# A change to a kernel

A Trainium2 kernel in Tile. Each change is traced through the code before it is run; then its result is given, and at the end why.

## The inputs

From the reference program:

~~~python
D_MODEL = 1024
BATCH = 1
SEQ = 256
DEPTH = 1
PLE_DIM = 256
HEAD_DIM = 64
D_MIX = D_MODEL
SB_HEADS = D_MIX // 2 // HEAD_DIM
RET_HEADS = D_MIX // 2 // HEAD_DIM
SB_WIDTH = SB_HEADS * HEAD_DIM
RET_WIDTH = RET_HEADS * HEAD_DIM
D_IN = 3 * SB_WIDTH + 4 * RET_WIDTH
Q_BLOCK = 128
RET_CHUNK = 128
ROPE_BASE = 10000.0
N_EXPERTS = 32
TOP_K = 4
D_EXPERT = D_MODEL
SWIGLU_LIMIT = 7.0
SWIGLU_ALPHA = 1.702
MOE_BLOCK = 128
EPS = 1e-6
GRID_W = 64
N_Q_HEADS = 8
N_KV_HEADS = 2
Q_PER_KV = N_Q_HEADS // N_KV_HEADS
ATTN_WIDTH = N_Q_HEADS * HEAD_DIM
KV_WIDTH = N_KV_HEADS * HEAD_DIM
ROPE_THETA = 10000.0
AXIAL_DIM = HEAD_DIM // 2
SSD_D_INNER = D_MODEL
SSD_HEADDIM = 64
SSD_HEADS = SSD_D_INNER // SSD_HEADDIM
SSD_GROUPS = 2
SSD_HEADS_PER_GROUP = SSD_HEADS // SSD_GROUPS
SSD_STATE = 128
CONV_K = 5
CHUNK = 128
CONV_CH = SSD_D_INNER + 2 * SSD_GROUPS * SSD_STATE
N_BRANCH = 2
D_FF = ((8 * D_MODEL // 3 + 255) // 256) * 256
D_IN_PROJ = sum(IN_SPLITS)
def setup_inputs(seed=0):
    out = dict(first_inputs(seed))
    for name, value in second_inputs(seed + 1).items():
        if name != "x":
            out[name + "_2"] = value
    return out
def setup_inputs(seed=0):
    import zlib
    import numpy as np
    out = dict(_drawn_inputs(seed))
    spreads = {}
    factors = {'sb_q_gain': 2.984,
     'b_up_gate': 4.549,
     'b_down': 5.169,
     'g_ple_norm': 8.0,
     'q_norm_2': 8.0,
     'k_norm_2': 8.0,
     'conv_b_2': 2.752}
    for name, (base, spread) in spreads.items():
        noise = np.random.default_rng([zlib.crc32(name.encode()), seed]).standard_normal(out[name].shape)
        drawn = base * np.exp(spread * noise) if base else spread * noise
        out[name] = __import__('jax').numpy.asarray(drawn.astype(out[name].dtype))
    for name, factor in factors.items():
        out[name] = (out[name] * factor).astype(out[name].dtype)
    return out
~~~

## The kernel

This version passes the check below. Parts that the changes do not touch are left out, as marked.

~~~python
import math
from contextlib import ExitStack
import numpy as np
import concourse.bass as bass
import concourse.tile as tile
from concourse import mybir
from concourse.masks import make_identity
F32 = mybir.dt.float32
F32R = mybir.dt.float32r
I32 = mybir.dt.int32
AF = mybir.ActivationFunctionType
ALU = mybir.AluOpType
AX = mybir.AxisListType
PSUM = bass.MemoryType.PSUM
P = 128
D = 1024
T = 256
EPS = 1e-6
NEG = -1e30
SLOTS = 64
CAP = 64
G = 4
# ... lines 23 to 30 left out
RING3 = 5
CW, CB, GMIX, GFFN, GPLE, G1PRE, G2PRE, GSSD, GNG, GNB = 0, 60, 72, 80, 88, 96, 104, 112, 120, 124
def f32(ap):
    return ap.bitcast(F32)
def half(n):
    return slice(n * 512, n * 512 + 512)
def blk(b):
    return slice(b * P, b * P + P)
# ... lines 39 to 41 left out
def weave(steps, pieces, per=1):
# ... lines 43 to 61 left out
        return self.ts[self.i][i]
class Net:
    def __init__(self, tc, a, out, ctx):
        self.tc, self.nc, self.a, self.out, self.ctx = tc, tc.nc, a, out, ctx
        e = ctx.enter_context
        self.cp = e(tc.tile_pool(name="const", bufs=1))
        self.rings = [e(tc.tile_pool(name="ring", bufs=5))]
# ... lines 69 to 74 stand in the diff
        self.splits()
        self.sm = e(tc.tile_pool(name="small", bufs=2))
    def pool(self, es, name, bufs=1, **kw):
        return es.enter_context(self.tc.tile_pool(name=name, bufs=bufs, reuse_waits="tile", **kw))
    def splits(self):
        self.wsp = self.pool(self.right, "wsplit", 3, side="right")
    def raw(self):
        self.turn += 1
# ... lines 83 to 88 stand in the diff
    def oldest(self):
        last = [(i, p) for p in self.rings for i in [j for j, q in enumerate(self.used) if q is p][-5:]]
        return [(p, "raw") for _, p in sorted(last, key=lambda t: t[0])]
    def rows_of(self, w, n):
        raw = self.raw().rearrange("p a f -> p (a f)").rearrange("p (c f) -> p c f", c=n)
        self.nc.sync.dma_start(raw, w.rearrange("(c p) f -> p c f", p=P))
        return raw
    def chunk(self, parts):
        raw = self.raw()
        o = 0
        for w in parts:
            rows, n = w.shape
            self.nc.sync.dma_start(raw[:, :rows // P, o:o + n], w.rearrange("(c p) f -> p c f", p=P))
            o += n
        return raw
    def split(self, raw, c, n=512, kc=2):
        hi = self.wsp.tile([P, 2, 512], F32R, name="whi")
        lo = self.wsp.tile([P, 2, 512], F32R, name="wlo")
        self.hilo(hi[:, :kc, :n], lo[:, :kc, :n], raw[:, c:c + kc, :n])
        return hi, lo
    def hilo(self, hi, lo, src):
        a = self.nc.scalar.copy(hi, src)
        b = self.nc.vector.tensor_tensor(lo, src, f32(hi), op=ALU.subtract)
        self.last = (a.ins, b.ins)
# ... lines 113 to 121 left out
        for ins in self.pin:
            es.enter_context(self.tc.issue_after(ins))
        return self.r, (raws, units)
    def lin(self, xh, xl, w, pool, ps, k0=0, nk=None, tag="lin", done=None, pre=(), last=None):
# ... lines 126 to 132 left out
        for c0 in range(0, kn, 4):
            kc = min(4, kn - c0)
            raw = pre[0][c0 // 4] if pre and c0 // 4 < len(pre[0]) else self.chunk([w[c0 * P:(c0 + kc) * P]])
# ... lines 136 to 157 left out
    def lin_t(self, xh, xl, parts, pool, tag="lin", done=None, pre=()):
        nc = self.nc
        nk = parts[0].shape[0] // P
        ps = [pool.tile([P, 2, T], F32, name=f"pt_{tag}", tag=tag) for _ in range(2)]
        for c0 in range(0, nk, 4):
            raw = pre[0][c0 // 4] if pre and c0 // 4 < len(pre[0]) else self.chunk([w[c0 * P:c0 * P + 512] for w in parts])
            for c1 in (0, 2):
                hi, lo = pre[1].pop(0) if pre and pre[1] else self.split(raw, c1)
                for c in range(2):
                    k = c0 + c1 + c
                    for j in range(4):
                        o = ps[j // 2][:, j % 2, :]
                        cs = blk(j)
# ... lines 171 to 182 left out
        ps = [p.tile([P, 4, P], F32, name=f"tr_{t}", tag=t) for p, t in pools]
# ... lines 184 to 201 left out
        self.last, self.pin = (i.ins, j.ins), pin
# ... lines 203 to 206 left out
    def rstd(self, ss, n, dim, name="rs", dst=None):
# ... lines 208 to 210 left out
    def rms(self, x, dst=None, ss=None):
        nc = self.nc
        if ss is None:
            ss = self.squares(x, 0, self.sm.tile([P, 2, 2], F32, name="ss4"))
# ... lines 215 to 217 left out
        return self.rstd(s2, 2, D, dst=dst)
# ... lines 219 to 240 left out
    def start(self):
        nc, cp, a = self.nc, self.cp, self.a
        nc.scalar.preload_act_table_set("natural_log_exp_and_others")
        self.xt = cp.tile([P, 2, D], F32, name="xt")
# ... lines 245 to 256 left out
        self.ident = cp.tile([P, P], F32, name="ident")
# ... lines 258 to 264 left out
        self.junk = cp.tile([P, 512], F32, name="junk")
        self.gc = cp.tile([P, P], F32, name="gc")
        return g8
    def columns(self, g8, pool, tag):
        ps = pool.tile([P, 8], F32, name="pvec8", tag=tag)
        self.nc.tensor.transpose(ps, g8, self.ident[:8, :8])
        self.nc.vector.tensor_copy(self.gc[:, GMIX:GMIX + 8], ps)
    def small_loads(self, pool):
# ... lines 273 to 285 left out
        self.wr = cp.tile([P, 8, 32], F32, name="wr")
# ... lines 287 to 295 left out
    def dma_start(self, out, in_):
        self.later.append(lambda: self.nc.sync.dma_start(out, in_))
    def more_columns(self, pool, tag):
        ps = pool.tile([P, P], F32, name="pvec", tag=tag)
# ... lines 300 to 303 left out
        self.nc.gpsimd.tensor_tensor(self.wr, self.wr, g, op=ALU.mult)
# ... lines 305 to 309 left out
        nc.gpsimd.iota(pi, pattern=[[0, 1]], base=0, channel_multiplier=1)
# ... lines 311 to 348 left out
    def mixer(self, g8):
        nc, a, tc, xt = self.nc, self.a, self.tc, self.xt
        with ExitStack() as es:
            p1 = self.pool(es, "mixA")
            p2 = self.pool(es, "mixB", 2)
            pl = self.pool(es, "pslin", 4, space=PSUM)
# ... lines 355 to 357 left out
            xh = self.big.tile([P, 8, T], F32R, name="xh", tag="g0")
            xl = self.big.tile([P, 8, T], F32R, name="xl", tag="g1")
# ... lines 360 to 374 left out
            def rope_tables():
# ... lines 376 to 379 left out
                for n in ("ret_q", "ret_k"):
# ... lines 381 to 383 left out
                    for b in range(2):
                        for hf in range(2):
                            s = slice(hf * 32, hf * 32 + 32)
                            o = slice((1 - hf) * 32, (1 - hf) * 32 + 32)
# ... lines 388 to 401 left out
                nc.gpsimd.memset(bones, 0.0)
                for h in range(2):
                    nc.gpsimd.memset(bones[h * 64:h * 64 + 64, h * 64:h * 64 + 64], 1.0 / 64)
                K.update(bones=bones, ntri=ntri, nones=nones)
            def decays():
                dif_i = p2.tile([P, T], I32, name="dif_i", tag="gy2")
                nc.gpsimd.iota(dif_i, pattern=[[1, T]], base=0, channel_multiplier=-1)
# ... lines 409 to 415 stand in the diff
                K["dec"] = dec
            def group(col, done, **kw):
                return self.lin(xh, xl, w[:, half(col)], pl, [], done=done, **kw)
            def heads(rope_n, name, gc=None):
                q_ = []
                o = "qk".index(name[0]) * 4
                qT = turned["ab".index(name[1])][:, o:o + 4]
                def done(ps):
                    for b in range(2):
                        q = p2.tile([P, 8, 64], F32, name="hq", bufs=4)
                        nc.scalar.activation(q.rearrange("p h d -> p (h d)"), ps[b], AF.Copy, scale=r1[:, b:b + 1])
                        sq = p2.tile([P, 8, 64], F32, name="hsq")
                        nc.scalar.activation(sq.rearrange("p h d -> p (h d)"), ps[b], AF.Square, scale=r1[:, b:b + 1])
                        ss = self.sm.tile([P, 8], F32, name="hss")
                        nc.vector.tensor_reduce(ss, sq, AX.X, ALU.add)
                        r = self.rstd(ss, 8, 64, "h")
                        nc.vector.tensor_tensor(q, q, r.unsqueeze(2).to_broadcast([P, 8, 64]), op=ALU.mult)
                        if rope_n:
                            rc, rs = rope[rope_n]
                            sw = p2.tile([P, 8, 64], F32, name="hsq")
                            for hf in range(2):
                                s = slice(hf * 32, hf * 32 + 32)
                                o = slice((1 - hf) * 32, (1 - hf) * 32 + 32)
                                nc.vector.tensor_tensor(sw[:, :, s], q[:, :, o], rs[:, b, s].unsqueeze(1).to_broadcast([P, 8, 32]), op=ALU.mult)
                            nc.vector.tensor_tensor(q, q, rc[:, b, :].unsqueeze(1).to_broadcast([P, 8, 64]), op=ALU.mult)
                            nc.vector.tensor_tensor(q, q, sw, op=ALU.add)
                        q_.append(q)
                def turn():
                    for b in range(2):
                        pt = pm.tile([P, 4, P], F32, name="pt", tag="m")
                        for c in range(4):
                            nc.tensor.transpose(pt[:, c, :], q_[b][:, 2 * c:2 * c + 2, :].rearrange("p h d -> p (h d)"), self.ident)
                        if gc is not None:
                            nc.scalar.activation(qT[:, :, blk(b)], pt, AF.Copy, scale=gc())
# ... lines 450 to 457 stand in the diff
                        if centre:
                            h = v[:, b, :].rearrange("p (h d) -> p h d", d=64)
                            m = self.sm.tile([P, 8], F32, name="hss")
                            nc.vector.tensor_reduce(m, h, AX.X, ALU.add)
                            nc.vector.scalar_tensor_tensor(h, m.unsqueeze(2).to_broadcast([P, 8, 64]), -1.0 / 64, h, ALU.mult, ALU.add)
                return v, done
            def scores(kT, qT, h):
                hs = slice((h % 2) * 64, (h % 2) * 64 + 64)
                z = pm.tile([P, 512], F32, name="z", tag="m")
                nc.tensor.matmul(z[:, 0:256], kT[hs, h // 2, 0:P], qT[hs, h // 2, :], start=True, stop=True)
                nc.tensor.matmul(z[:, 256:384], kT[hs, h // 2, P:T], qT[hs, h // 2, P:T], start=False, stop=True, skip_group_check=True)
                return z
            def values(v, wt, h, py):
                o = slice((h % 2) * 64, (h % 2) * 64 + 64)
                nc.tensor.matmul(py[o, :], v[:, 0, h * 64:h * 64 + 64], wt[:, 0:256], start=True, stop=False)
# ... lines 473 to 482 stand in the diff
                    g = p2.tile([P, 512], F32, name="hq", bufs=4)
                    nc.scalar.activation(g, ps[b], AF.Copy, scale=r1[:, b:b + 1])
                    e = p2.tile([P, 512], F32, name="hsq")
                    nc.scalar.activation(e, g, AF.Abs)
                    nc.scalar.activation(e, e, AF.Exp, scale=-1.0)
                    nc.scalar.activation(e, e, AF.Ln, bias=1.0)
                    nc.vector.scalar_tensor_tensor(e, g, 0.0, e, ALU.min, ALU.subtract)
                    nc.scalar.activation(e, e, AF.Exp)
                    nc.vector.tensor_tensor(rg[:, b, :], g, e, op=ALU.mult)
            S = {}
# ... lines 493 to 495 left out
            def stick1(h):
# ... lines 497 to 499 left out
                nc.scalar.activation(sp, sp, AF.Exp, scale=-1.0)
# ... lines 501 to 504 left out
            def stick2(h):
# ... lines 506 to 510 left out
                wt = p2.tile([P, 384], F32, name="wt", bufs=4)
# ... lines 512 to 514 left out
            def stick3(h):
                if h % 2 == 0:
                    S["py"] = py_.tile([P, T], F32, name="py", tag="y")
# ... lines 518 to 526 left out
            def ret1(h):
                dec = K["dec"]
                z = scores(kb, qb, h)
                wt = p2.tile([P, 384], F32, name="wt", bufs=4)
# ... lines 531 to 535 left out
                    R["py", h // 2] = pm.tile([P, T], F32, name="py", tag="m")
# ... lines 537 to 548 left out
                nc.vector.tensor_tensor(y, R["py", c], R["y2", c], op=ALU.mult)
                nc.vector.tensor_scalar(y, y, self.gc[:, GNG + c:GNG + c + 1], self.gc[:, GNB + c:GNB + c + 1], ALU.mult, ALU.add)
                R["y", c] = y
            def gate_turn(i):
                pg = pl.tile([P, 2, T], F32, name="pg", tag="lin")
# ... lines 554 to 573 left out
            po = [[], []]
# ... lines 575 to 578 left out
            def add(n, ps):
                for b in range(2):
                    nc.vector.tensor_tensor(xt[:, b, half(n)], xt[:, b, half(n)], ps[b], op=ALU.add)
                if n == 0:
                    self.turn_half(0, pm, "m")
# ... lines 584 to 593 left out
            weave([group(0, qa_done, pre=pre), group(1, ka_done, pre=(self.raws, [])), group(2, va_done), group(3, qb_done), group(4, kb_done),
                   group(5, vb_done), group(6, rg_done), wout(0)], pieces, per=20)
            with ExitStack() as e1:
                for i, _ in enumerate(wout(1, add)):
                    if i == 1:
                        e1.enter_context(tc.issue_after(self.mm))
    def moe(self, stop=None):
        nc, a, tc, xt = self.nc, self.a, self.tc, self.xt
# ... lines 602 to 673 stand in the diff
                            nc.tensor.matmul(ps[j][q * 64:q * 64 + 64], xst[:, k, i], raw[:, half(2 * q + j)], start=k == 0, stop=k == 7, skip_group_check=True)
                u = b1.tile([P, 2, 512], F32, name="u")
                nc.scalar.copy(u[:, 0], ps[0])
                nc.vector.tensor_copy(u[:, 1], ps[1])
# ... lines 678 to 684 stand in the diff
                        nc.tensor.transpose(ph[:, c].rearrange("p q s -> p (q s)"), u[:, j, blk(c)], self.ident)
                    h = b2.tile([P, 4, 2, SLOTS], F32, name="h")
                    o = ex * 4 + j
                    nc.vector.tensor_tensor(h, ph, bT[:, :, o:o + 3:2].unsqueeze(3).to_broadcast([P, 4, 2, SLOTS]), op=ALU.add)
                    gl, li = h[:, :, 0], h[:, :, 1]
                    nc.vector.tensor_scalar(gl, gl, 7.0, None, ALU.min)
                    sg = b2.tile([P, 4, SLOTS], F32, name="sg")
                    nc.scalar.activation(sg, gl, AF.Sigmoid, scale=1.702)
                    nc.vector.tensor_scalar(li, li, 7.0, -7.0, ALU.min, ALU.max)
                    nc.vector.scalar_tensor_tensor(li, li, 1.0, gl, ALU.add, ALU.mult)
                    nc.vector.tensor_tensor(hT[:, 4 * j:4 * j + 4], sg, li, op=ALU.mult)
                H[ex] = hT
            def down(ex):
                hT = H.pop(ex)
                py = p_y.tile([P, 512], F32, name="py", tag="y")
                for k in range(8):
                    if k % 2 == 0:
                        raw = self.rows_of(a["w_down"][0, ex][k * P:k * P + 256], 2)
                    for n in range(2):
                        nc.tensor.matmul(py[n * 64:n * 64 + 64], hT[:, k], raw[:, k % 2, half(n)], start=k == 0, stop=k == 7, skip_group_check=True)
                if ex % 2 == 0:
                    Y[ex // 2] = b1.tile([P, 2, 512], F32, name="yy")
# ... lines 707 to 720 stand in the diff
                        pool, tag = (p_y, "y") if last and n else (p_m, "m")
                        po = pool.tile([P, 512], F32, name="po", tag=tag)
# ... lines 723 to 752 stand in the diff
                    if g + 1 < NG:
                        if i == 0:
                            select(g + 1)
# ... lines 756 to 768 stand in the diff
            self.right.close()
# ... lines 770 to 800 stand in the diff
            gm = b1.tile([P, 2, 32], F32, name="gm", tag="S0")
# ... lines 802 to 835 stand in the diff
                    nc.vector.tensor_tensor(ha[:, f], ha[:, f], v[0], op=ALU.mult)
                    nc.vector.tensor_scalar(v[1], v[1], -7.0, 1.0, ALU.max, ALU.add)
                    nc.vector.tensor_tensor(ha[:, f], ha[:, f], v[1], op=ALU.mult)
                for n in range(2):
# ... lines 840 to 869 stand in the diff
                nc.gpsimd.memset(iota[:, CAP:], -5.0)
            ustr = b2.tile([P, P], F32, name="ustr", tag="sg")
# ... lines 872 to 893 stand in the diff
            wide = lambda t: t.to_broadcast([P, 2, 32])
            for b in range(2):
                nc.vector.scalar_tensor_tensor(lg[:, b], pr[:, b], r[:, b:b + 1], self.brow, ALU.mult, ALU.add)
                nc.vector.max(m8[:, b], lg[:, b])
            nc.vector.tensor_tensor(eq, lg, wide(m8[:, :, 3:4]), op=ALU.is_equal)
            nc.vector.tensor_tensor(gt, lg, wide(m8[:, :, 3:4]), op=ALU.is_gt)
            flat = lambda t: t.rearrange("p b e -> p (b e)")
            nc.vector.tensor_tensor_scan(flat(cs), flat(keep), flat(eq), 0.0, ALU.mult, ALU.add)
# ... lines 902 to 917 stand in the diff
            for b in range(2):
                nc.scalar.activation(ex[:, b], lg[:, b], AF.Exp, bias=nm[:, b:b + 1])
            nc.vector.tensor_tensor(ex, ex, sel, op=ALU.mult)
# ... lines 921 to 932 stand in the diff
            nc.vector.tensor_reduce(mr, ps, AX.X, ALU.max)
            nc.vector.tensor_scalar(flag, mr, float(CAP + 1), None, ALU.is_ge)
        yield
# ... lines 936 to 943 stand in the diff
                gt = p2.tile([P, 512], F32, name="gt", tag="hT")
                s = xt[:, b, half(n)]
                nc.scalar.activation(gt, ps[b], AF.Sigmoid, scale=r[:, b:b + 1])
                nc.vector.tensor_tensor(gt, gt, self.pj[:, b, half(n)], op=ALU.mult)
                nc.vector.tensor_tensor(s, s, gt, op=ALU.add)
        with ExitStack() as es:
            r, pre = self.ahead_of(es, [w[:, half(0)]], lambda f: self.feat(xt, GPLE, xh, xl, pm, between=f),
                                   lambda: self.rms(xt, p1.tile([P, 2], F32, name="rple", tag="rple")))
            for n, (pool, tag) in enumerate(pw):
                run(self.lin(xh, xl, w[:, half(n)], pool, [], tag=tag, done=lambda ps, n=n: done(n, ps), pre=() if n else pre))
    def broadcast_rows(self, r, pool, p2, pm, name, tag="m"):
        nc = self.nc
        dg = p2.tile([P, 2, P], F32, name="diag", tag="t1", bufs=4)
        for b in range(2):
            nc.vector.tensor_scalar(dg[:, b], self.ident, r[:, b:b + 1], None, ALU.mult)
        ps = pm.tile([P, T], F32, name="prow", tag=tag)
# ... lines 960 to 962 left out
        nc.scalar.copy(R, ps)
# ... lines 964 to 968 left out
    def post_norm(self, grow, tiles):
        nc, xt = self.nc, self.xt
        ss = self.sm.tile([P, 2, 2], F32, name="ss4")
# ... lines 972 to 989 left out
    def mixer2(self):
        nc, a, tc, xt = self.nc, self.a, self.tc, self.xt
        with ExitStack() as es:
# ... lines 993 to 998 left out
            ident, ones = self.ident, self.ones
            K = {}
            xh = p1.tile([P, 8, T], F32R, name="xh", tag="xh")
            xl = p1.tile([P, 8, T], F32R, name="xl", tag="xl")
            ss = self.squares(xt, 0, self.sm.tile([P, 2, 2], F32, name="ss4"))
# ... lines 1004 to 1012 left out
            def constants():
# ... lines 1014 to 1023 left out
                at = p1.tile([64, 4, P], F32R, name="at")
# ... lines 1025 to 1032 left out
                sel = p1.tile([64, 16, 64], F32R, name="sel")
# ... lines 1034 to 1040 left out
            def rope_tables():
                for n in ("q", "k"):
# ... lines 1043 to 1045 left out
                    for b in range(2):
                        cs = self.cos[:, b, 32:64].rearrange("p (a f) -> p a f", a=2)
# ... lines 1048 to 1103 left out
            def dt_lin():
                ps = pw.tile([P, 512], F32, name="ps_dt", tag="lin")
                for c0 in (0, 4):
                    raw = self.chunk([w[c0 * P:c0 * P + 512, 3328:3360]])
# ... lines 1108 to 1170 left out
            Q = {}
# ... lines 1172 to 1183 left out
            def qk_heads(name, n, b):
                q, sq = Q[name, b]
                ss = self.sm.tile([P, n], F32, name=f"hs{n}")
# ... lines 1187 to 1212 left out
                        nc.tensor.transpose(pt[:, c, blk(b)], Q["k2", b][:, c].rearrange("p i d -> p (i d)"), ident)
                nc.scalar.copy(kT, pt)
            y = p1.tile([P, 8, T], F32, name="y")
            E, EB, ST = {}, {}, {}
# ... lines 1217 to 1228 left out
            def decay(h):
                gg = h // 8
                pr = pm.tile([P, 2, 2, P], F32, name="pr", tag="m")
# ... lines 1232 to 1246 left out
                    nc.tensor.matmul(pe, K["sel"][:, h:h + 2].rearrange("p i e -> p (i e)"),
                                     K["at"][:, 1:3].rearrange("p c l -> p (c l)"), start=True, stop=True)
# ... lines 1249 to 1254 left out
                py = py_.tile([P, 2, T], F32, name="py", tag="y")
# ... lines 1256 to 1268 left out
            def scores(h):
# ... lines 1270 to 1277 left out
                pr = p2.tile([P, 2, T], F32, name="prob", tag="E", bufs=4)
# ... lines 1279 to 1286 left out
            def probs(h):
                pr = Q.pop(("p", h))
# ... lines 1289 to 1292 left out
                pT = p2.tile([P, 2, T], F32, name="pT", tag="E", bufs=4)
                nc.scalar.copy(pT, pt)
                Q["pT", h] = pT
            def attend(h):
                i, c, kv = h % 2, h // 2, h // 4
                if i == 0:
                    Q["po"] = pm.tile([P, T], F32, name="pov", tag="m")
# ... lines 1300 to 1312 left out
            gates = p1.tile([P, 16, T], F32, name="gates")
# ... lines 1314 to 1321 left out
            Y = []
# ... lines 1323 to 1328 left out
                sg = p2.tile([P, T], F32, name="sg", tag="t1", bufs=4)
# ... lines 1330 to 1405 left out
    def ffn2(self, out=None):
        nc, a, xt = self.nc, self.a, self.xt
        F = 2816
        with ExitStack() as es:
# ... lines 1410 to 1413 left out
            xh = p1.tile([P, 8, T], F32R, name="xh")
            xl = p1.tile([P, 8, T], F32R, name="xl")
# ... lines 1416 to 1420 left out
            K = {}
# ... lines 1422 to 1441 left out
def program(tc, a, out, stop=None, start=None):
    with ExitStack() as ctx:
# ... lines 1444 to 1446 left out
        with tc.tile_pool(name="ring2", bufs=5) as ring2, tc.tile_pool(name="big", bufs=1) as big:
# ... lines 1448 to 1451 left out
            else:
                with tc.tile_pool(name="trig", bufs=1) as tp, tc.tile_pool(name="trigp", bufs=1, space=PSUM) as pp:
# ... lines 1454 to 1498 left out
~~~

## The check

Each version is built for the chip and then run in the instruction-level simulator with its race detector on. The run must end, and the outputs must be finite and agree with the reference within bounds. A version can fail by a data race, a semaphore race, a deadlock, NaN or inf, wrong values, a read of memory that it has not written, or a refusal by the build. The simulator fills memory that was never written with NaN and refuses most reads of bytes that still belong to an earlier tile. Tile gives a tile its slot at its first write; tiles of one tag take their slots in the order in which the code first writes them, while other ready work may be reordered; a deadlock over slots is found when the kernel is built.

## Change 1, to the kernel above

~~~diff
--- before.py
+++ after.py
@@ -69,6 +69,7 @@
         self.turn = 0
         self.order = []
         self.used = []
+        self.retire = None
         self.rT = self.ss = None
         self.later = []
         self.right = ctx.enter_context(ExitStack())
@@ -83,6 +84,8 @@
         for f in self.later[:6]:
             f()
         self.later = self.later[6:]
+        if self.retire and self.order[0][1] == "g0":
+            self.retire()
         pool, tag = self.order.pop(0) if self.order else (self.rings[self.turn % len(self.rings)], "raw")
         self.used.append(pool)
         return pool.tile([P, 4, 512], F32, name="raw", tag=tag)
@@ -409,7 +412,7 @@
                 dif = p2.tile([P, T], F32, name="dif", tag="gy", bufs=4)
                 nc.gpsimd.tensor_copy(dif, dif_i)
                 nc.gpsimd.affine_select(dif, dif, pattern=[[1, T]], compare_op=ALU.is_ge, fill=-NEG, base=0, channel_multiplier=-1)
-                dec = p1.tile([P, 8, T], F32, name="dec")
+                dec = self.big.tile([P, 8, T], F32, name="dec", tag="g4")
                 lg = np.log(np.float32(1.0) - np.float32(2.0) ** (np.float32(-5.0) - np.arange(8, dtype=np.float32)))
                 for h in range(8):
                     nc.scalar.activation(dec[:, h, :], dif, AF.Exp, scale=float(lg[h]))
@@ -450,8 +453,9 @@
                         else:
                             nc.scalar.copy(qT[:, :, blk(b)], pt)
                 return qT, done, turn
-            def plain(name, centre=False):
-                v = p1.tile([P, 2, 512], F32, name=f"v_{name}")
+            vs = self.big.tile([P, 2, 2, 512], F32, name="vs", tag="g5")
+            def plain(i, centre=False):
+                v = vs[:, i]
                 def done(ps):
                     for b in range(2):
                         nc.scalar.activation(v[:, b, :], ps[b], AF.Copy, scale=r1[:, b:b + 1])
@@ -473,10 +477,10 @@
                 nc.tensor.matmul(py[o, P:T], v[:, 1, h * 64:h * 64 + 64], wt[:, 256:384], start=False, stop=True)
             qa, qa_done, qa_turn = heads(None, "qa", lambda: K["gq8"])
             ka, ka_done, ka_turn = heads(None, "ka", lambda: self.gcol["sb_k"])
-            va, va_done = plain("va")
+            va, va_done = plain(0)
             qb, qb_done, qb_turn = heads("ret_q", "qb")
             kb, kb_done, kb_turn = heads("ret_k", "kb")
-            vb, vb_done = plain("vb", True)
+            vb, vb_done = plain(1, True)
             rg = p1.tile([P, 2, 512], F32, name="rg")
             def rg_done(ps):
                 for b in range(2):
@@ -602,72 +606,80 @@
         NG = 32 // G
         with ExitStack() as es:
             b1 = self.pool(es, "moe1")
-            hnh = b1.tile([P, 2, D], F32R, name="hnh")
-            hnl = b1.tile([P, 2, D], F32R, name="hnl")
+            hn = b1.tile([P, 2, D], F32, name="hn")
             gates = b1.tile([P, 2, 32], F32, name="gates")
             posm = b1.tile([P, 2, 32], F32, name="posm")
             iota = b1.tile([P, SLOTS], F32, name="iota")
             bT = b1.tile([P, 4, P], F32, name="bT")
             flag = b1.tile([1, 1], I32, name="flag")
-            gT = b1.tile([32, T], F32, name="gT")
-            b2 = self.pool(es, "moe2", 2)
+            gT = b1.tile([32, T], F32, name="gT", tag="cg2")
+            bd = b1.tile([32, D], F32, name="bd", tag="yy")
+            nc.scalar.dma_start(bd, a["b_down"][0])
+            b2 = self.pool(es, "moe2")
             p_up = self.pool(es, "psup", 2, space=PSUM)
             p_h = self.pool(es, "psh", 2, space=PSUM)
             p_y = self.pool(es, "psy", 2, space=PSUM)
             p_m = self.pool(es, "psm", 2, space=PSUM)
             self.right.close()
             ring3 = self.pool(self.right, "ring3", RING3, side="right")
-            self.order = (self.oldest() + [(self.big, f"g{i}") for i in range(3)] + [(ring3, "raw")] * RING3) * 40
+            old, g = self.oldest(), [(self.big, f"g{i}") for i in range(6)]
+            self.order = (old[:5] + [g[2]] + old[5:7] + [g[0], g[1], g[4]] + old[7:8] + [g[5]] + old[8:] + [(ring3, "raw")] * RING3) * 40
             route = self.route(b1, b2, p_h, p_y, p_m, gates, gT, posm, iota, bT, flag)
-            r, chosen = next(route)
             S, SG, XST, CG, Y, H, U = {}, {}, {}, {}, {}, {}, {}
+            extra = []
             def select(g):
                 es_ = slice(g * G, g * G + G)
-                S[g] = [b1.tile([P, G, SLOTS], F32R, name=f"S{b}") for b in range(2)]
+                S[g] = [b1.tile([P, G, SLOTS], F32, name=f"S{b}") for b in range(2)]
                 SG[g] = [b1.tile([P, G, SLOTS], F32, name=f"SG{b}") for b in range(2)]
                 XST[g] = (self.big if g % 2 else b1).tile([P, 8, G, SLOTS], F32, name="xst", tag="g3" if g % 2 else "xst")
                 for b in range(2):
-                    i = nc.vector.tensor_tensor(S[g][b], iota.unsqueeze(1).to_broadcast([P, G, SLOTS]),
+                    nc.vector.tensor_tensor(S[g][b], iota.unsqueeze(1).to_broadcast([P, G, SLOTS]),
                                             posm[:, b, es_].unsqueeze(2).to_broadcast([P, G, SLOTS]), op=ALU.is_equal)
-                return i.ins
             def select_gates(g):
                 es_ = slice(g * G, g * G + G)
                 for b in range(2):
-                    nc.gpsimd.tensor_tensor(SG[g][b], f32(S[g][b]),
+                    nc.gpsimd.tensor_tensor(SG[g][b], S[g][b],
                                             gates[:, b, es_].unsqueeze(2).to_broadcast([P, G, SLOTS]), op=ALU.mult)
-            def gather(g, k2):
-                ps = p_m.tile([P, 2, G, SLOTS], F32, name="pg", tag="m")
+            def gather(g, k2, first=False):
+                flat = lambda t: t.rearrange("p e s -> p (e s)")
+                ps = None if first else p_m.tile([P, 2, G, SLOTS], F32, name="pg", tag="m")
                 for kk in range(2):
-                    for b in range(2):
-                        for i, src in enumerate((hnh, hnl)):
-                            nc.tensor.matmul(ps[:, kk].rearrange("p e s -> p (e s)"), src[:, b, blk(2 * k2 + kk)], S[g][b].rearrange("p e s -> p (e s)"),
-                                             start=kk == 0 and b == 0 and i == 0, stop=b == 1 and i == 1, skip_group_check=True)
-                x, gain = XST[g][:, 2 * k2:2 * k2 + 2], self.gc[:, GFFN + 2 * k2:GFFN + 2 * k2 + 2]
-                flat = lambda t: t.rearrange("p k e s -> p k (e s)")
-                if k2 % 2:
-                    i = nc.vector.tensor_tensor(flat(x), flat(ps), gain.unsqueeze(2).to_broadcast([P, 2, G * SLOTS]), op=ALU.mult)
+                    k = 2 * k2 + kk
+                    o = p_m.tile([P, G, SLOTS], F32, name="pg1", tag="m") if first else ps[:, kk]
+                    for b in range(2):
+                        nc.tensor.matmul(flat(o), hn[:, b, blk(k)], flat(S[g][b]), start=b == 0 and (first or kk == 0), stop=b == 1, skip_group_check=True)
+                    if first:
+                        turn_out(g, k, o, kk)
+                if not first:
+                    if k2 % 2:
+                        gain = self.gc[:, GFFN + 2 * k2:GFFN + 2 * k2 + 2].unsqueeze(2).to_broadcast([P, 2, G * SLOTS])
+                        nc.vector.tensor_tensor(XST[g][:, 2 * k2:2 * k2 + 2].rearrange("p k e s -> p k (e s)"), ps.rearrange("p k e s -> p k (e s)"), gain, op=ALU.mult)
+                    else:
+                        for kk in range(2):
+                            turn_out(g, 2 * k2 + kk, ps[:, kk], 0)
+            def turn_out(g, k, o, on):
+                x, gain = XST[g][:, k], self.gc[:, GFFN + k:GFFN + k + 1]
+                if on:
+                    nc.vector.tensor_scalar(x, o, gain, None, ALU.mult)
                 else:
-                    for kk in range(2):
-                        i = nc.scalar.activation(flat(x)[:, kk], flat(ps)[:, kk], AF.Copy, scale=gain[:, kk:kk + 1])
-                return i.ins
+                    nc.scalar.activation(x, o, AF.Copy, scale=gain)
             def combine_weights(g):
                 for i in range(0, G, 2):
                     ps = p_m.tile([P, T], F32, name="pcg", tag="m")
                     for b in range(2):
                         nc.tensor.transpose(ps[:, blk(b)], SG[g][b][:, i:i + 2].rearrange("p e s -> p (e s)"), self.ident)
-                    cg = b1.tile([P, T], F32, name=f"cg{g % 2}{i}")
+                    cg = b1.tile([P, T], F32, name=f"cg{i}")
                     nc.scalar.copy(cg, ps)
                     CG[(g * G + i) // 2] = cg
-            def normed(k2):
-                cs = slice(k2 * 256, k2 * 256 + 256)
-                for b in range(2):
-                    i = nc.scalar.activation(hnh[:, b, cs], xt[:, b, cs], AF.Copy, scale=r[:, b:b + 1])
-                    nc.vector.scalar_tensor_tensor(hnl[:, b, cs], xt[:, b, cs], r[:, b:b + 1], f32(hnh[:, b, cs]), ALU.mult, ALU.subtract)
-                return i.ins
-            def up(ex):
+            def normed(n):
+                nc.scalar.activation(hn[:, 0, half(n)], xt[:, 0, half(n)], AF.Copy, scale=r[:, 0:1])
+                nc.gpsimd.tensor_scalar(hn[:, 1, half(n)], xt[:, 1, half(n)], r[:, 1:2], 0.0, ALU.mult, ALU.add)
+            def up(ex, ahead=None):
                 xst, i = XST[ex // G], ex % G
                 ps = [p_up.tile([P, 512], F32, name="pu") for _ in range(2)]
                 for k in range(8):
+                    if ahead:
+                        ahead(k)
                     raw = self.rows_of(a["w_up_gate"][0, ex][blk(k)], 1)[:, 0]
                     for j in range(2):
                         for q in range(2):
@@ -678,7 +690,7 @@
                 U[ex] = u
             def act(ex):
                 u = U.pop(ex)
-                hT = b2.tile([P, 8, SLOTS], F32, name="hT")
+                hT = b1.tile([P, 8, SLOTS], F32, name="hT31", tag="xst") if ex == 31 else b2.tile([P, 8, SLOTS], F32, name="hT")
                 for j in range(2):
                     ph = p_h.tile([P, 4, 2, SLOTS], F32, name="ph")
                     for c in range(4):
@@ -707,14 +719,13 @@
                 y = Y[ex // 2][ex % 2 * 64:ex % 2 * 64 + 64]
                 nc.scalar.copy(y[:, 0], py[0:64])
                 nc.vector.tensor_copy(y[:, 1], py[64:128])
-            def down_bias(n):
-                bd = b2.tile([P, 512], F32, name="bd", tag="h")[0:32]
-                nc.scalar.dma_start(bd, a["b_down"][0][:, half(n)])
-                for b in range(2):
-                    po = p_m.tile([P, 512], F32, name="pbd", tag="m")
-                    nc.tensor.matmul(po, gT[:, blk(b)], bd, start=True, stop=True)
-                    s = xt[:, b, half(n)]
-                    nc.vector.tensor_tensor(s, s, po, op=ALU.add)
+            def down_bias():
+                for n in range(2):
+                    for b in range(2):
+                        po = p_m.tile([P, 512], F32, name="pbd", tag="m")
+                        nc.tensor.matmul(po, gT[:, blk(b)], bd[:, half(n)], start=True, stop=True)
+                        s = xt[:, b, half(n)]
+                        nc.vector.tensor_tensor(s, s, po, op=ALU.add)
             def combine(c, last=False):
                 for n in range(2):
                     for b in range(2):
@@ -723,30 +734,29 @@
                         nc.tensor.matmul(po, CG[c][:, blk(b)], Y[c][:, n], start=True, stop=True)
                         s = xt[:, b, half(n)]
                         nc.vector.tensor_tensor(s, s, po, op=ALU.add)
-            normed(0)
-            last = select(0)
-            with tc.issue_after(last):
-                for k2 in range(4):
-                    if k2 > 0:
-                        normed(k2)
-                    i = gather(0, k2)
-                    if k2 == 1:
-                        last = i
-            with tc.issue_after(last):
+            with tc.manual_schedule(engines={mybir.EngineType.PE, mybir.EngineType.SP}):
+                r = next(route)
+                for n in range(2):
+                    normed(n)
+                select(0)
+                gather(0, 0, True)
                 next(route)
                 select_gates(0)
-            extra = self.ple_proj(b1, p_m)
-            with tc.manual_schedule(engines={mybir.EngineType.PE, mybir.EngineType.SP}):
-                for ex in range(32):
+                up(0, lambda k: gather(0, k // 2 + 1, True) if k in (0, 2, 4) else None)
+                next(route)
+                act(0)
+                down_bias()
+                combine_weights(0)
+                select(1)
+                gather(1, 0)
+                for ex in range(1, 29):
                     g, i = ex // G, ex % G
+                    if ex == 20:
+                        self.retire = lambda: extra.append(self.ple_proj(p_m))
                     up(ex)
-                    if ex == 31:
-                        act(ex)
-                        break
-                    if ex > 0:
-                        down(ex - 1)
+                    down(ex - 1)
                     act(ex)
-                    if ex % 2 == 0 and ex > 0:
+                    if ex % 2 == 0:
                         combine(ex // 2 - 1)
                     if i == 0:
                         combine_weights(g)
@@ -756,13 +766,19 @@
                         gather(g + 1, i)
                         if i == 3:
                             select_gates(g + 1)
-                    else:
-                        next(extra)
-                    if ex in (4, 5):
-                        down_bias(ex - 4)
-            self.more_tokens(flag, posm, gates, hnh, hnl, b1, b2, p_up, p_m)
+                    if ex in (24, 25):
+                        next(extra[0])
+            self.more_tokens(flag, posm, gates, hn, b1, b2, p_up, p_m)
             with tc.manual_schedule(engines={mybir.EngineType.PE, mybir.EngineType.SP}):
-                down(30)
+                for ex in range(29, 32):
+                    up(ex)
+                    if ex == 31:
+                        act(ex)
+                    down(ex - 1)
+                    if ex < 31:
+                        act(ex)
+                    if ex == 30:
+                        combine(14)
                 down(31)
                 combine(15, True)
             self.order = []
@@ -770,31 +786,31 @@
             self.splits()
             if stop != "B":
                 self.ple((b1, b2, ((p_y, "y"), (p_up, "pu")), p_m))
-    def ple_proj(self, b1, p_m):
+    def ple_proj(self, p_m):
         nc, a = self.nc, self.a
-        p = [b1.tile([P, 256], F32, name=f"p{b}", tag=f"S{b}") for b in range(2)]
-        for b in range(2):
-            nc.scalar.dma_start(p[b], a["p"][0, 0][blk(b)])
+        self.retire = None
+        self.pj = self.big.tile([P, 2, D], F32, name="pj", tag="g0")
+        p = self.big.tile([P, 4, 512], F32, name="p", tag="g1")
+        p, pT = (p[:, i].rearrange("p (b d) -> p b d", b=2) for i in range(2))
+        self.order = [o for o in self.order if o[1] not in ("g0", "g1", "g5")]
+        nc.sync.dma_start(p, a["p"][0, 0].rearrange("(b p) d -> p b d", p=P))
         raw = self.rows_of(a["w_ple_proj"][0], 2)
-        yield
-        ps = p_m.tile([P, 2, T], F32, name="ppt", tag="m")
-        for b in range(2):
-            for c in range(2):
-                nc.tensor.transpose(ps[:, c, blk(b)], p[b][:, blk(c)], self.ident)
-        pT = [b1.tile([P, T], F32, name=f"pT{c}", tag=f"SG{c}") for c in range(2)]
-        for c in range(2):
-            nc.scalar.copy(pT[c], ps[:, c])
-        yield
-        self.pj = self.big.tile([P, 2, D], F32, name="pj", tag="g0")
-        self.order = [o for o in self.order if o[1] != "g0"]
-        for n in range(2):
+        def steps():
+            ps = p_m.tile([P, 2, T], F32, name="ppt", tag="m")
             for b in range(2):
-                ps = p_m.tile([P, 512], F32, name="ppj", tag="m")
                 for c in range(2):
-                    nc.tensor.matmul(ps, pT[c][:, blk(b)], raw[:, c, half(n)], start=c == 0, stop=c == 1)
-                nc.scalar.copy(self.pj[:, b, half(n)], ps)
-        yield
-    def more_tokens(self, flag, posm, gates, hnh, hnl, b1, b2, p_up, p_m):
+                    nc.tensor.transpose(ps[:, c, blk(b)], p[:, b, blk(c)], self.ident)
+            nc.scalar.copy(pT, ps)
+            yield
+            for n in range(2):
+                for b in range(2):
+                    ps = p_m.tile([P, 512], F32, name="ppj", tag="m")
+                    for c in range(2):
+                        nc.tensor.matmul(ps, pT[:, c, blk(b)], raw[:, c, half(n)], start=c == 0, stop=c == 1)
+                    nc.scalar.copy(self.pj[:, b, half(n)], ps)
+            yield
+        return steps()
+    def more_tokens(self, flag, posm, gates, hn, b1, b2, p_up, p_m):
         nc, a, tc, xt = self.nc, self.a, self.tc, self.xt
         more = nc.values_load(flag[0:1, 0:1], min_val=0, max_val=1)
         with tc.If(more > 0):
@@ -802,34 +818,31 @@
             nc.vector.scalar_tensor_tensor(gm, posm, float(CAP + 1), gates, ALU.is_ge, ALU.mult)
             gd = tc.dram_tile([P, 2, 32], F32, name="gd")
             nc.sync.dma_start(gd, gm)
-            xT = self.big.tile([P, 8, T], F32, name="xT", tag="g3")
+            xT = self.big.tile([P, 8, T], F32, name="xT", tag="g1")
+            ha = b1.tile([P, 8, T], F32, name="ha", tag="xst")
             for b in range(2):
                 for c0 in (0, 4):
-                    cs = slice(c0 * P, c0 * P + 512)
-                    t = b2.tile([P, 512], F32, name="xsum", tag="h")
-                    nc.vector.tensor_tensor(t, f32(hnh[:, b, cs]), f32(hnl[:, b, cs]), op=ALU.add)
                     ps = p_m.tile([P, 4, P], F32, name="pxt", tag="m")
                     for c in range(4):
-                        nc.tensor.transpose(ps[:, c], t[:, blk(c)], self.ident)
+                        nc.tensor.transpose(ps[:, c], hn[:, b, blk(c0 + c)], self.ident)
                     gain = self.gc[:, GFFN + c0:GFFN + c0 + 4].unsqueeze(2).to_broadcast([P, 4, P])
                     nc.vector.tensor_tensor(xT[:, c0:c0 + 4, blk(b)], ps, gain, op=ALU.mult)
-            ha = b1.tile([P, 8, T], F32, name="ha", tag="xst")
             with tc.For_i(0, 32, 1) as ev:
-                gc = b1.tile([P, 2], F32, name="gcx", tag="S1")
+                gc = b1.tile([P, 2], F32, name="gcx", tag="rff")
                 nc.sync.dma_start(gc, gd[:, :, bass.ds(ev, 1)].rearrange("p b o -> p (b o)"), allow_slow_non_contiguous=True)
-                bc = b1.tile([P, 16], F32, name="bc", tag="SG0")
+                bc = b1.tile([P, 16], F32, name="bc", tag="iota")
                 nc.sync.dma_start(bc, a["b_up_gate"][0][bass.ds(ev, 1)].rearrange("o (c p) -> p (o c)", p=P), allow_slow_non_contiguous=True)
                 wu = a["w_up_gate"][0][bass.ds(ev, 1)].rearrange("o (c p) f -> p (o c) f", p=P)
                 wd = a["w_down"][0][bass.ds(ev, 1)].rearrange("o (c p) f -> p (o c) f", p=P)
                 for f in range(8):
                     v = []
                     for i in range(2):
-                        wt = b1.tile([P, 8, P], F32, name="wtf", tag="u")
+                        wt = self.big.tile([P, 8, P], F32, name="wtf", tag="g5")
                         nc.sync.dma_start(wt, wu[:, :, blk(8 * i + f)])
                         ps = p_up.tile([P, T], F32, name="pf", tag="pu")
                         for k in range(8):
                             nc.tensor.matmul(ps, wt[:, k], xT[:, k], start=k == 0, stop=k == 7)
-                        t = b2.tile([P, T], F32, name="hf", tag="h")
+                        t = b1.tile([P, T], F32, name="hf", tag=("S1", "SG1")[i])
                         nc.vector.tensor_scalar(t, ps, bc[:, 8 * i + f:8 * i + f + 1], 7.0, ALU.add, ALU.min)
                         v.append(t)
                     nc.scalar.activation(ha[:, f], v[0], AF.Sigmoid, scale=1.702)
@@ -840,30 +853,32 @@
                     pb = [p_m.tile([P, 512], F32, name="pfd", tag="m") for _ in range(2)]
                     for k in range(8):
                         if k % 2 == 0:
-                            wt = b1.tile([P, 2, 512], F32, name="wdf", tag="yy")
+                            wt = self.big.tile([P, 2, 512], F32, name="wdf", tag="g5")
                             nc.sync.dma_start(wt, wd[:, k:k + 2, half(n)])
                         for b in range(2):
                             nc.tensor.matmul(pb[b], ha[:, k, blk(b)], wt[:, k % 2], start=k == 0, stop=k == 7)
                     for b in range(2):
                         nc.vector.scalar_tensor_tensor(xt[:, b, half(n)], pb[b], gc[:, b:b + 1], xt[:, b, half(n)], ALU.mult, ALU.add)
     def turn_half(self, n, pool, tag):
-        nc, xt = self.nc, self.xt
         if n == 0:
             self.rT = self.big.tile([P, 8, T], F32, name="rT", tag="g3")
             self.ss = self.sm.tile([P, 2, 2], F32, name="ss4")
         for b in range(2):
-            ps = pool.tile([P, 4, P], F32, name="ptr", tag=tag)
-            for c in range(4):
-                nc.tensor.transpose(ps[:, c, :], xt[:, b, blk(4 * n + c)], self.ident)
-            nc.vector.tensor_copy(self.rT[:, 4 * n:4 * n + 4, blk(b)], ps)
-            nc.scalar.activation(self.junk, xt[:, b, half(n)], AF.Square, accum_out=self.ss[:, b, n:n + 1])
+            self.turn_quarter(n, b, pool, tag)
+    def turn_quarter(self, n, b, pool, tag):
+        nc, xt = self.nc, self.xt
+        nc.scalar.activation(self.junk, xt[:, b, half(n)], AF.Square, accum_out=self.ss[:, b, n:n + 1])
+        ps = pool.tile([P, 4, P], F32, name="ptr", tag=tag)
+        for c in range(4):
+            nc.tensor.transpose(ps[:, c, :], xt[:, b, blk(4 * n + c)], self.ident)
+        nc.vector.tensor_copy(self.rT[:, 4 * n:4 * n + 4, blk(b)], ps)
     def route(self, b1, b2, p_h, p_y, p_m, gates, gT, posm, iota, bT, flag):
         nc, a, tc, xt = self.nc, self.a, self.tc, self.xt
         with ExitStack() as es:
             pl = self.pool(es, "route")
             braw = b2.tile([P, 512], F32, name="braw", tag="hT")
             nc.scalar.dma_start(braw, a["b_up_gate"][0].rearrange("e (q f) -> (e q) f", f=512))
-            io_i = b2.tile([P, SLOTS], I32, name="io_i", tag="sg")
+            io_i = b1.tile([P, SLOTS], I32, name="io_i", tag="S0")
             nc.gpsimd.iota(io_i, pattern=[[1, SLOTS]], base=1, channel_multiplier=0)
             nc.gpsimd.tensor_copy(iota, io_i)
             if CAP < SLOTS:
@@ -872,22 +887,29 @@
             nc.gpsimd.affine_select(ustr, self.ones, pattern=[[1, P]], compare_op=ALU.is_gt, fill=0.0, base=0, channel_multiplier=-1)
             wide6 = b2.tile([P, 8, 2, 32], F32, name="wide6", tag="h")
             keep, lg, gt, eq, cs, sel = (wide6[:, i] for i in range(6))
+            id4 = wide6[:, 6, 0]
             nc.gpsimd.memset(keep, 1.0)
             nc.gpsimd.memset(keep[:, 1, 0:1], 0.0)
+            nc.vector.tensor_reduce(id4, self.ident.rearrange("p (j e) -> p e j", j=4), AX.X, ALU.add)
+            if self.rT is None:
+                self.turn_half(0, p_y, "y")
             rT, ss = self.rT, self.ss
-            if rT is None:
-                self.turn_half(0, p_y, "y")
-                rT, ss = self.rT, self.ss
-            pr = p_h.tile([P, 2, 32], F32, name="pr", tag="ph")
+            p4 = p_h.tile([P, T], F32, name="p4", tag="ph")
             for n in range(2):
                 if n == 1:
-                    self.turn_half(1, p_m, "m")
-                for b in range(2):
-                    for k in range(4 * n, 4 * n + 4):
-                        nc.tensor.matmul(pr[:, b], rT[:, k, blk(b)], self.wr[:, k], start=k == 0 and b == 0, stop=k == 7, skip_group_check=True)
+                    for b in range(2):
+                        self.turn_quarter(1, b, p_m, "m")
+                for j in range(4):
+                    k = 4 * n + j
+                    nc.tensor.matmul(p4[j * 32:j * 32 + 32], self.wr[:, k], rT[:, k], start=n == 0, stop=n == 1, skip_group_check=True)
             s2 = self.sm.tile([P, 2], F32, name="ss2")
             nc.vector.tensor_tensor(s2, ss[:, :, 0], ss[:, :, 1], op=ALU.add)
             r = self.rstd(s2, 2, D, dst=b1.tile([P, 2], F32, name="rff"))
+            l4 = b1.tile([P, T], F32, name="l4", tag="SG0")
+            nc.vector.tensor_copy(l4, p4)
+            pr = p_h.tile([P, 2, 32], F32, name="pr", tag="ph")
+            for b in range(2):
+                nc.tensor.matmul(pr[:, b], l4[:, blk(b)], id4, start=b == 0, stop=True, skip_group_check=True)
             ex = gt
             m8 = pl.tile([P, 2, 8], F32, name="m8")
             cg = pl.tile([P, 2], F32, name="cgt")
@@ -902,16 +924,12 @@
             nc.vector.tensor_reduce(cg, gt, AX.X, ALU.add)
             nc.vector.tensor_tensor(cs, cs, wide(cg.unsqueeze(2)), op=ALU.add)
             nc.vector.scalar_tensor_tensor(eq, cs, 4.0, eq, ALU.is_le, ALU.mult)
-            chosen = nc.vector.tensor_tensor(sel, eq, gt, op=ALU.add).ins
+            nc.vector.tensor_tensor(sel, eq, gt, op=ALU.add)
             pp = p_m.tile([P, 2, 32], F32, name="pp", tag="m")
             nc.tensor.matmul(flat(pp), ustr, flat(sel), start=True, stop=True)
             nc.tensor.matmul(pp[:, 1], self.ones, sel[:, 0], start=False, stop=True, skip_group_check=True)
             nc.vector.scalar_tensor_tensor(posm, pp, 1.0, sel, ALU.add, ALU.mult)
-            yield r, chosen
-            pb = p_y.tile([P, 4, P], F32, name="pb", tag="y")
-            for c in range(4):
-                nc.tensor.transpose(pb[:, c], braw[:, blk(c)], self.ident)
-            nc.scalar.copy(bT, pb)
+            yield r
             nm = pl.tile([P, 2], F32, name="nm")
             sm = pl.tile([P, 2], F32, name="smx")
             nc.vector.tensor_scalar(nm, m8[:, :, 0], -1.0, None, ALU.mult)
@@ -921,12 +939,17 @@
             nc.vector.tensor_reduce(sm, ex, AX.X, ALU.add)
             nc.vector.reciprocal(sm, sm)
             nc.vector.tensor_tensor(gates, ex, wide(sm.unsqueeze(2)), op=ALU.mult)
+            m = pl.tile([P, 1], F32, name="om")
+            nc.vector.tensor_reduce(m, posm, AX.XY, ALU.max)
+            yield
+            pb = p_y.tile([P, 4, P], F32, name="pb", tag="y")
+            for c in range(4):
+                nc.tensor.transpose(pb[:, c], braw[:, blk(c)], self.ident)
+            nc.scalar.copy(bT, pb)
             pgt = p_m.tile([32, T], F32, name="pgt", tag="m")
             for b in range(2):
                 nc.tensor.transpose(pgt[:, blk(b)], gates[:, b], self.ident)
             nc.scalar.copy(gT, pgt)
-            m = pl.tile([P, 1], F32, name="om")
-            nc.vector.tensor_reduce(m, posm, AX.XY, ALU.max)
             ps = p_m.tile([1, P], F32, name="pom", tag="m")
             nc.tensor.transpose(ps, m, self.ident)
             mr = pl.tile([1, 1], F32, name="omr")
@@ -936,8 +959,8 @@
     def ple(self, pools):
         nc, a, xt = self.nc, self.a, self.xt
         p1, p2, pw, pm = pools
-        xh = self.big.tile([P, 8, T], F32R, name="plexh", tag="g1")
-        xl = self.big.tile([P, 8, T], F32R, name="plexl", tag="g2")
+        xh = self.big.tile([P, 8, T], F32R, name="plexh", tag="g2")
+        xl = self.big.tile([P, 8, T], F32R, name="plexl", tag="g4")
         w = a["w_ple_gate"][0]
         def done(n, ps):
             for b in range(2):
~~~

### Trace

1. The hunks in order.
 - `Net.__init__` and `raw()`: new `self.retire`, called when the head of `self.order` is `"g0"`.
 - `decays`: `dec` moves from p1 to big tag g4.
 - `plain`: two p1 tiles become halves of `vs` in big tag g5.
 - `moe` setup: `hn` in F32 replaces `hnh`/`hnl`; `gT` shares cg2, `bd` shares yy; moe2 drops to one buffer; the order gains g4 and g5.
 - `select`, `gather`, `turn_out`, `normed`: F32 operands, first-group tiles `pg1`, cg0/cg2 only.
 - `up` gets `ahead`; `hT31` uses tag xst; `down_bias` is whole.
 - The expert loop runs 1..28, then `more_tokens`, then 29..31.
 - `ple_proj` runs from `retire`: `pj` in g0, `p`/`pT` in g1.
 - `more_tokens`: new tags g1, g5, rff, iota, S1, SG1.
 - `route`: `p4` by column tiles, `id4`, `l4`. `ple`: xh in g2, xl in g4.

2. Space in moe. big grows by g4 and g5, 2 × 8 KiB = 16 KiB. Savings: `hn` 8 KiB; one buffer of hT 2, h 2 and sg 1 KiB; two cg tiles 2 KiB; `gT` 1 KiB. That sums to 16 KiB, so growth is zero. In the mixer 16 KiB leaves p1 (`dec` 8, two `v` at 4 each) and enters big.

3. Router matmuls. `p4[j * 32:j * 32 + 32]` has M = 32 at start partitions 0, 32, 64, 96, each its own quadrant. `start=n == 0` clears that quadrant only, and n = 1 adds k = 4 + j. The Trainium skill's PSUM page says the clearing covers the bank × written quadrants, so the four groups do not disturb each other. `id4[p, e]` sums `ident[p, 32j + e]`, which is 1 where p mod 32 = e, so `l4.T @ id4` adds the four partials. `pr[:, 1]` with start False finds bits cleared by b = 0 and overwrites. The sums are right.

4. Does `gather(0, ...)` feed `up(0)` in time? `gather(0, 0, True)` writes k = 0, 1; the callback at k = 0, 2, 4 writes 2-3, 4-5, 6-7, each before that chunk is read. For later groups kk = 1, b = 0 has start False on columns whose bits kk = 0 cleared, so it overwrites. `hn` and `S` are both F32.

5. Single-buffered tags. `braw` (hT) is read in the third `next(route)`, before `act(0)` writes hT. `wide6` (h) is last needed in the second phase. `bd` is read before `down(0)` writes yy. `gT` is read by `down_bias` before `combine_weights(0)` writes cg2. At ex = 4, `combine(1)` reads cg2 before `combine_weights(1)` rewrites it; at 28, `combine(13)` comes before `combine_weights(7)`. `hT` for ex is written after `down(ex - 1)`; ex = 31 reverses that order but uses xst. These close.

6. `more_tokens` before expert 29. Experts 29..31 read `XST[7]`, in g3, while `ha` takes xst, whose `XST[6]` ended with `up(27)`. S1 and SG1 are free after `combine_weights(7)` at ex = 28. `iota` ended with `select(7)`, `r` with `normed`. xT in g1 follows `p`/`pT`, read by ex = 25. Closed.

7. Python in `ple_proj`: `p, pT = (p[:, i]... for i in range(2))`. Unpacking draws both values before it binds `p`, so both come from the tile. `p[:, 0]` becomes [P, 2, 256], matching the DMA. No fault.

8. When does `retire` fire? `self.oldest()` gives up to five entries per ring; the slices `old[5:7]`, `old[7:8]`, `old[8:]` fit ten. The cycle is then: old ×5, g2 (index 5), old ×2, g0 (8), g1 (9), g4 (10), old, g5, old ×2, ring3 ×5, i.e. 20 entries. An expert draws 8 raws in `up` and 4 in `down`. Before ex = 20: 8 + 19 × 12 = 236, and 236 mod 20 = 16. The twelve raws of ex = 20 are draws 236..247, so draw 248 (index 8, g0) is the first of `up(21)`. `extra[0]` exists by ex = 24, so no IndexError.

9. Which slot does the `w_ple_proj` raw take? The head at that moment is g0, g1, g4, old, g5. The filter `o[1] not in ("g0", "g1", "g5")` leaves g4 at the head. `raw = self.rows_of(a["w_ple_proj"][0], 2)` then calls `raw()` with retire None and pops `(self.big, "g4")`. This follows from g0, g1, g4 standing side by side, whatever the ring count. big has `bufs=1`, so g4 is a single slot.

10. Who reads it, and when is g4 drawn again? The reader is `nc.tensor.matmul(ps, pT[:, c, blk(b)], raw[:, c, half(n)], ...)`, after the `yield` in `steps`. `if ex in (24, 25): next(extra[0])` runs the transposes at 24 and this matmul at the end of 25. The filtered cycle has 17 entries. After the projection raw, the 17th expert raw gets g4: ex = 21 takes 12, so it is `up(22)` at k = 4.

11. Can that DMA start? It needs g4 released by the ex = 25 matmul. PE and SP are under `manual_schedule`, so PE order is code order: the ex = 25 matmul stands behind the `up(22)` k = 4 matmuls, which need that DMA's data. Expert raw 17 → projection matmul → `up(22)` → expert raw 17 is a cycle. Could hoisting the projection save it? Its PSUM tiles have tag m in p_m, first written in code order, and the `po` tiles of `combine(11)` at ex = 24 come earlier. They need `down(22)`, hence `up(22)`. With the projection's code left at ex = 24 and 25, the cycle stays.

12. Why did the earlier code survive holding this raw from 28 to 30? There it was drawn after 8 + 28 × 12 = 344 raws; with an 18-entry cycle, 344 mod 18 = 2, a five-slot ring. One held slot leaves four circulating. A one-slot big tag leaves none. A different length of `old` does not help: about 50 or more expert raws separate trigger and reader, and a cycle that long would need nine rings.

13. Weighing. Router, tag reuse, space and `more_tokens` close. The single g4 slot is held across the experts that must refill it, on every schedule, and it is met while slots are being assigned. The forecast is a deadlock over slots found at the build.

Verdict before the run: it deadlocks (chance of passing: 5 in 100).

### Result

The version deadlocked.

~~~text
DeadlockException: Deadlock detected!
Tile S0_4751 (needed by I-4756, InstTensorTensor from kernel.py::636) is waiting for a slot of tag 'S0' (without tag= or offset=, a tile's tag is its name) of pool 'moe1' (bufs=1); all of that tag's slots are held by S0_4247.
Tile S1_4752 (needed by I-4757, InstTensorTensor from kernel.py::636) is waiting for a slot of tag 'S1' (without tag= or offset=, a tile's tag is its name) of pool 'moe1' (bufs=1); all of that tag's slots are held by S1_4248.
Tile raw_4406 (needed by I-4407, InstDMACopy from kernel.py::97) is waiting for a slot of tag 'g4' of pool 'big' (bufs=1); all of that tag's slots are held by raw_4266.
If the tiles on a line above must be live at the same time, raise bufs= for their tag or give some of them another tag.
  line 1518, in kernel: with tile.TileContext(nc, schedule_with_timeline_sim=True) as tc:
~~~

## Trying a fix

Steps 9 to 11 found it: `raw_4266` is the projection weight holding g4, `raw_4406` the expert raw waiting for it; `S0_4751` and `S1_4752` queue behind. A repair can stop later expert raws drawing that slot; filtering g4 after the projection's draw does so.

~~~diff
--- before.py
+++ after.py
@@ -796,4 +796,5 @@
         nc.sync.dma_start(p, a["p"][0, 0].rearrange("(b p) d -> p b d", p=P))
         raw = self.rows_of(a["w_ple_proj"][0], 2)
+        self.order = [o for o in self.order if o[1] != "g4"]
         def steps():
             ps = p_m.tile([P, 2, T], F32, name="ppt", tag="m")
~~~

The projection still takes g4, but the later cycle is g2, ten old entries and five of `ring3`, so no expert waits on the ex = 25 matmul. No space is added. `plexl` takes g4 only in `ple`, after that reader, and `more_tokens` uses g1, g3 and g5. The order keeps hundreds of entries against about 130 draws left. The risk is a second fault in the moved `more_tokens` or in the router, which the build never reached. Chance of passing: 82 in 100.

The patched version passed the check.

The patched version passed, though not on a chip, so the check found no second fault behind the first. Whether its inputs enter the `If` of `more_tokens` is not shown. The patch cures the fault; it gives up g4 as an expert slot until `moe` ends. Adding g4 to the first filter, untested, would send the projection raw to a ring. "uses g1, g3 and g5" is wrong: `xT` moved to g1. "never reached" is wrong for the router, which precedes `up(22)`. "ten old entries" rests on left-out lines.

## Why change 1 failed

The deciding rule is that, where both run on an engine held to code order, a single slot's last reader must come in the code before the work fed by the slot's next tile. It comes from `bufs=1` of big and the PE order of `manual_schedule`. Before the change the projection raw came from a five-slot ring, so holding it left four slots circulating for the experts.

On a chip. The build stops while the instructions are being ordered, so no program exists and nothing reaches a chip.

The trace in hindsight. The forecast was right. Steps 9 to 11 decided it, and they hold: the tag that the projection raw pops, its next draw, and its reader.

Recounted: 236 draws before ex = 20, trigger at 248, cycles of 20 and then 17, 344 mod 18 = 2 for the earlier code, 16 KiB saved against 16 KiB added. Step 8's ten entries of `oldest()` were inferred from the slices, because the lines that fill `self.rings` are left out. Step 12's nine rings is wrong, because the trigger moves with the cycle: with seven rings the cycle has 45 entries, the trigger is draw 278, and g4 is next drawn at 319, after draw 307 that ends ex = 25. With the two rings of step 8, 60 expert raws lie between trigger and reader, and the cycle of waits stands.

The message settles that one `raw` tile held g4 while a later one waited. That the holder is the projection raw comes from the code, and the patched version bears it out: with g4 taken out of the later draws, and the matmul still at ex = 25, the check passes. The S0 and S1 lines, which the trace did not name, were consequences: they went with the same patch. Step 13's finding that router, tag reuse, space and `more_tokens` close agrees with the pass.

To carry over. When a change moves a draw from a cyclic slot list to another point of the loop, find the tag it now pops, that tag's slot count, and whether, on an engine held to code order, the tile's last reader comes before the work fed by the first later draw that needs its slot; for a single slot that is the tag's next draw.
